# A change to a kernel

A Trainium2 kernel in raw Bass. Each change is traced through the code before it is run; then its result is given, and at the end why.

## The inputs

From the reference program:

~~~python
D_MODEL = 1024
BATCH = 1
SEQ = 512
DEPTH = 1
GRID_W = 64
CTX_LEN = 256
N_MIXERS = 4
MIX_WIDTH = D_MODEL
GROUP_WIDTH = MIX_WIDTH // N_MIXERS
HEAD_DIM = 64
NA_HEADS = GROUP_WIDTH // HEAD_DIM
FOURIER_HEADS = GROUP_WIDTH // HEAD_DIM
CONV_K = 3
POOL_WINDOWS = (2, 4, 8, 16)
POOL_GROUPS = len(POOL_WINDOWS)
POOL_GROUP = GROUP_WIDTH // POOL_GROUPS
WIN_ROWS = 8
WIN_COLS = 16
N_PROJ_CHUNKS = 8
IN_COLS = N_PROJ_CHUNKS * GROUP_WIDTH
N_EXPERTS = 16
N_EXPERT_GROUPS = 4
EXPERTS_PER_GROUP = N_EXPERTS // N_EXPERT_GROUPS
TOP_K = 2
MOE_HIDDEN = D_MODEL // 2
EPS = 1e-6
kernel_name = "hybrid_parallel_mixer_dit_block"
F32 = jnp.float32
_drawn_inputs = setup_inputs
def setup_inputs(seed: int = 0) -> dict:
    key = jax.random.key(seed)
    ks = jax.random.split(key, 22)
    nrm = lambda k, shape, s: jax.random.normal(k, shape, F32) * s
    return {
        "x": nrm(ks[0], (BATCH, SEQ, D_MODEL), 1.0),
        "c": nrm(ks[1], (BATCH, D_MODEL), 1.0),
        "ctx": nrm(ks[2], (BATCH, CTX_LEN, D_MODEL), 1.0),
        "c_ctx": nrm(ks[3], (D_MODEL,), 1.0),
        "ada_w": nrm(ks[4], (DEPTH, D_MODEL, 6 * D_MODEL), 0.5 * D_MODEL ** -0.5),
        "ada_b": nrm(ks[5], (DEPTH, 6 * D_MODEL), 0.02),
        "norm1_g": 1.0 + nrm(ks[6], (DEPTH, D_MODEL), 0.02),
        "norm2_g": 1.0 + nrm(ks[7], (DEPTH, D_MODEL), 0.02),
        "w_in": nrm(ks[8], (DEPTH, D_MODEL, IN_COLS), D_MODEL ** -0.5),
        "conv_w": nrm(ks[9], (DEPTH, CONV_K, GROUP_WIDTH), CONV_K ** -0.5),
        "pool_w": nrm(ks[10], (DEPTH, POOL_GROUPS, POOL_GROUP, POOL_GROUP), POOL_GROUP ** -0.5),
        "pool_scale": 1.0 + nrm(ks[11], (DEPTH, GROUP_WIDTH), 0.1),
        "na_rpb": nrm(ks[12], (DEPTH, NA_HEADS, 2 * WIN_ROWS - 1, 2 * WIN_COLS - 1), 0.1),
        "w_out": nrm(ks[13], (DEPTH, MIX_WIDTH, D_MODEL), MIX_WIDTH ** -0.5),
        "router_w": nrm(ks[14], (D_MODEL, N_EXPERTS), D_MODEL ** -0.5),
        "router_b": nrm(ks[15], (N_EXPERTS,), 0.01),
        "moe_w1": nrm(ks[16], (DEPTH, N_EXPERTS, D_MODEL, MOE_HIDDEN), D_MODEL ** -0.5),
        "moe_w3": nrm(ks[17], (DEPTH, N_EXPERTS, D_MODEL, MOE_HIDDEN), D_MODEL ** -0.5),
        "moe_w2": nrm(ks[18], (DEPTH, N_EXPERTS, MOE_HIDDEN, D_MODEL), MOE_HIDDEN ** -0.5),
        "final_g": 1.0 + nrm(ks[19], (D_MODEL,), 0.02),
    }
def setup_inputs(seed=0):
    import zlib
    import numpy as np
    out = dict(_drawn_inputs(seed))
    spreads = {}
    factors = {'norm1_g': 3.277,
     'pool_scale': 2.789,
     'na_rpb': 47.022,
     'final_g': 8.111,
     'norm2_g': 8.0,
     'router_b': 8.0}
    for name, (base, spread) in spreads.items():
        noise = np.random.default_rng([zlib.crc32(name.encode()), seed]).standard_normal(out[name].shape)
        drawn = base * np.exp(spread * noise) if base else spread * noise
        out[name] = __import__('jax').numpy.asarray(drawn.astype(out[name].dtype))
    for name, factor in factors.items():
        out[name] = (out[name] * factor).astype(out[name].dtype)
    return out
~~~

## The kernel

This version passes the check below. Parts that the changes do not touch are left out, as marked.

~~~python
from contextlib import ExitStack
import numpy as np
import concourse.bass as bass
from concourse import mybir
F32 = mybir.dt.float32
I32 = mybir.dt.int32
F32R = mybir.dt.float32r
BF16 = mybir.dt.bfloat16
ALU = mybir.AluOpType
ACT = mybir.ActivationFunctionType
AX = mybir.AxisListType.X
P = 128
D = 1024
N = 512
L = 256
KD = D // P
NT = N // P
LT = L // P
GW = 256
HD = 64
HEADS = GW // HD
ROWS, COLS = 8, 64
WIN_COLS = 16
RPB_R, RPB_C = 15, 31
NE = 16
GROUPS = 4
FF = 512
KF = FF // P
EPS = 1e-6
SCALE = HD ** -0.5
BIG = 1e30
OVER = 8
NB = NE + OVER
EMPTY = 4096
PAD_C = 16
TAB = 960
RUN = 48 * RPB_R
# ... lines 38 to 43 stand in the diff
          dft_seq, dft_head, pool_inv, out):
    h2_dram = nc.dram_tensor("h2_rows", (N, D), F32, kind="Internal").ap()
    y_dram = nc.dram_tensor("expert_rows", (NB * P, D), F32, kind="Internal").ap()
    tab_dram = nc.dram_tensor("bias_table", (HEADS, TAB), F32, kind="Internal").ap()
    base = (nc.sbuf_base + 31) // 32 * 32
    stack = ExitStack()
    with stack:
        def at(name, offset, shape, dt=F32):
            return nc.alloc_sbuf_tensor_at(name, shape, dt, offset=base + int(offset))
        def sem(name):
            return stack.enter_context(nc.semaphore(name))
        w1_sb = [at(f"w1_{b}", 48 * K1 * b, [P, KD, FF]) for b in range(2)]
        w3_sb = [at(f"w3_{b}", 48 * K1 * b + 16 * K1, [P, KD, FF]) for b in range(2)]
        w2_sb = [at(f"w2_{b}", 48 * K1 * b + 32 * K1, [P, KF, D]) for b in range(2)]
        ada = [at(f"ada_{i}", 16 * K1 * i, [P, KD, 512]) for i in range(4)]
        yT = at("yT", 0, [P, 8, N])
        av = at("av", 16 * K1, [P, 2, N])
        z = at("z", 20 * K1, [P, 2, N + 2])
        cv = at("cv", 25 * K1, [P, 2, N])
        s8 = at("s8", 29 * K1, [P, N + 16])
        up = at("up", 32 * K1, [P, 2, N + 16])
        s2 = at("s2", 36.5 * K1, [P, 2, N + 16])
        s4 = at("s4", 41 * K1, [P, 2, N + 16])
        zero = at("zero", 46 * K1, [P, 256])
        dft_sb = at("dft_sb", 48 * K1, [P, NT, N])
        bias = at("bias", 64 * K1, [P, HEADS, NSEG * 16, ROWS])
        raw = at("raw", 78 * K1, [P, HEADS, 48, RPB_R])
        sw = at("sw", 78 * K1, [P, 2, 384])
        pr = at("pr", 81 * K1, [P, 2, 640])
        pT = at("pT", 86 * K1, [P, 2, 640])
        tabpad = at("tabpad", 91 * K1, [HEADS, TAB])
        dpool = at("dpool", 91 * K1, [P, 2, N])
        win = [at(f"win_{i}", (96 + 8 * i) * K1, [P, KD, GW]) for i in range(4)]
# ... lines 77 to 79 left out
        hT_hi = at("hT_hi", 48 * K1, [P, KD, N], F32R)
        hT_lo = at("hT_lo", 160 * K1, [P, KD, N], F32R)
        win_hi = [at(f"win_hi_{i}", 12 * K1 * i, [P, KD, P], F32R) for i in range(2)]
# ... lines 83 to 93 left out
        rows = at("rows", 144 * K1, [P, 4, D])
        G1, SH2, SC2, G2 = range(4)
        hT = at("hT", 160 * K1, [P, KD, N])
# ... lines 97 to 105 left out
        xg = [at(f"xg_{b}", (160 + 4 * b) * K1, [P, D]) for b in range(2)]
# ... lines 107 to 130 left out
        ones = small("ones", [P, P])
# ... lines 132 to 148 left out
        idx = small("idx", [P, NB], I32)
        idx1 = [small(f"idx1_{b}", [P, 8], I32) for b in range(2)]
# ... lines 151 to 193 left out
        bank = [psum[:, i, :] for i in range(8)]
# ... lines 195 to 199 left out
        win_in = [sem(f"win_in{i}") for i in range(4)]
# ... lines 201 to 240 left out
        ada_dve = sem("ada_dve")
        rowsum_ok = sem("rowsum_ok")
        rows_act = sem("rows_act")
        kv_ok = sem("kv_ok")
# ... lines 245 to 248 left out
        h_hi_ok = sem("h_hi_ok")
        h_lo_dve = sem("h_lo_dve")
        h_lo_gp = sem("h_lo_gp")
        w_hi_ok = sem("w_hi_ok")
# ... lines 253 to 290 left out
        route_ok = sem("route_ok")
        slots_ok = sem("slots_ok")
        idx1_ok = sem("idx1_ok")
        gather_go = sem("gather_go")
        xg_in = [sem(f"xg_in{b}") for b in range(2)]
        xt_ok = sem("xt_ok")
# ... lines 297 to 305 left out
        x_lo_ok = sem("x_lo_ok")
        w3_hi_ok = sem("w3_hi_ok")
        w3_lo_ok = sem("w3_lo_ok")
        w2_hi_ok = [sem(f"w2_hi_ok{half}") for half in range(2)]
        w2_lo_ok = [sem(f"w2_lo_ok{half}") for half in range(2)]
        y0_ok = sem("y0_ok")
        y1_ok = sem("y1_ok")
        y0_copied = sem("y0_copied")
        y1_copied = sem("y1_copied")
        ysb_free = [sem(f"ysb_free{b}") for b in range(2)]
        gat_in = [[sem(f"gat_in{i}_{k}") for k in range(2)] for i in range(NT)]
        part_ok = sem("part_ok")
        x2_ok = sem("x2_ok")
        ss3_ok = sem("ss3_ok")
        root3_ok = sem("root3_ok")
        res_ok = sem("res_ok")
        out_done = sem("out_done")
        dve_step = sem("dve_step")
        block = stack.enter_context(nc.Block())
        ada_v = ada_w[0].rearrange("(k p) n -> p k n", p=P)
        win_v = w_in[0].rearrange("(k p) n -> p k n", p=P)
        wout_v = w_out[0].rearrange("(k p) n -> p k n", p=P)
        x_v = x[0].rearrange("(t p) d -> p t d", p=P)
        ctx_v = ctx[0].rearrange("(t p) d -> p t d", p=P)
        out_v = out[0].rearrange("(t p) d -> p t d", p=P)
        def row_of(ap, n, parts=P):
            return bass.AP(ap.tensor, ap.offset, [[0, parts], [1, n]])
        A_V, A_B, A_C, P_IN, Q_IN, K_IN, V_IN, F_IN = range(8)
        ORDER = [K_IN, V_IN, Q_IN, F_IN, P_IN, A_V, A_C, A_B]
        FILL = [(F_IN, 0), (F_IN, 1), (P_IN, 0), (P_IN, 1), (A_V, 0), (A_V, 1),
                (A_C, 0), (A_C, 1), (A_B, 0), (A_B, 1)]
        N_ACT_FILL = 6
# ... lines 338 to 344 stand in the diff
            return t.rearrange("p (c r) -> p r c", r=ROWS)
        def natural(t):
            return t.rearrange("p (r c) -> p r c", r=ROWS)
        @block.sync
        def _(sp):
            sp.dma_start(vec[0:8, :], c.rearrange("a (k p) -> (a k) p", p=P)).then_inc(vec_in, 16)
            sp.dma_start(vec[8:16, :], c_ctx.rearrange("(k p) -> k p", p=P)).then_inc(vec_in, 16)
            sp.dma_start(ctx_sb[:], ctx_v).then_inc(ctx_in, 16)
            for i in range(2):
                sp.dma_start(ada[i][:], ada_v[:, :, i * 512:(i + 1) * 512]).then_inc(ada_in[i], 16)
            sp.dma_start(vec[16:24, :], norm1_g.rearrange("a (k p) -> (a k) p", p=P)).then_inc(vec2_in, 16)
            sp.dma_start(vec[24:26, :], pool_scale.rearrange("a (k p) -> (a k) p", p=P)).then_inc(vec2_in, 16)
            sp.dma_start(vec[26:32, :], conv_w[0].rearrange("j (k p) -> (j k) p", p=P)).then_inc(vec2_in, 16)
            sp.dma_start(vec[32:48, :], ada_b[0, 0:2 * D].rearrange("(k p) -> k p", p=P)).then_inc(vec2_in, 16)
            for i in range(2):
                sp.dma_start(x1[:, 2 * i:2 * i + 2, :], x_v[:, 2 * i:2 * i + 2, :]).then_inc(x_in[i], 16)
                sp.dma_start(ada[2 + i][:], ada_v[:, :, (2 + i) * 512:(3 + i) * 512]).then_inc(ada_in[2 + i], 16)
            def load_win(i):
                n = ORDER[i]
                sp.dma_start(win[i % 4][:], win_v[:, :, n * GW:(n + 1) * GW]).then_inc(win_in[i % 4], 16)
            def load_ada(n):
                a = ADA_SLOT[n]
                if n < 8:
                    sp.wait_ge(ada_pe, n - 3)
                else:
                    sp.wait_ge(ada_dve, n - 7 if n < 11 else 6)
                sp.dma_start(ada[a][:], ada_v[:, :, n * 512:(n + 1) * 512]).then_inc(ada_in[a], 16)
            load_win(0)
            load_win(1)
            sp.wait_ge(rows_zero, 1)
            sp.dma_start(rows[0:1, :, :].rearrange("p a d -> p (a d)"),
# ... lines 376 to 379 left out
            for h in range(HEADS):
                sp.dma_start(raw[:, h].rearrange("p a b -> p (a b)"),
                             bass.AP(tab_dram.tensor, h * TAB,
# ... lines 383 to 393 left out
            sp.dma_start(rb[:], bass.AP(router_b.tensor, router_b.offset,
# ... lines 395 to 401 left out
            for i in range(4, 8):
                sp.wait_ge(*((kv_ok, (4, 10, 12)[i - 4]) if i < 7 else (pj_ok, 2)))
# ... lines 404 to 407 left out
            sp.wait_ge(kv_ok, 12)
# ... lines 409 to 433 left out
            sp.wait_ge(xg_in[0], 16)
            load_first(moe_w3, w3_sb, 1, w3_in)
            def load_expert(b, e, s):
                sp.wait_ge(h1_ok, s - 1)
                sp.dma_start(w1_sb[b][:], moe_w1[0, bass.ds(e, 1)].rearrange("a (k p) f -> p (a k) f", p=P)
                             ).then_inc(w1_in[b], 16)
                sp.wait_ge(h3_ok, s - 1)
                sp.dma_start(w3_sb[b][:], moe_w3[0, bass.ds(e, 1)].rearrange("a (k p) f -> p (a k) f", p=P)
                             ).then_inc(w3_in[b], 16)
                sp.wait_ge(y1_ok, s - 1)
                sp.dma_start(w2_sb[b][:], moe_w2[0, bass.ds(e, 1)].rearrange("a (k p) f -> p (a k) f", p=P)
# ... lines 445 to 448 left out
            sp.wait_ge(route_ok, 1)
            n_pairs = sp.value_load(ints[0:1, 8:9], min_val=0, max_val=OVER // 2) + NE // 2
            with sp.If(n_pairs > NE // 2):
                with sp.Fori(NE // 2, n_pairs) as i:
                    for b in range(2):
                        e = sp.value_load(ints[0:1, bass.ds(i * 2 + b - NE, 1)], min_val=0, max_val=NE - 1)
# ... lines 455 to 460 left out
        def _(gp):
# ... lines 462 to 474 left out
            gp.memset(rows[:].rearrange("p a d -> p (a d)"), 0.0).then_inc(rows_zero, 1)
            gp.memset(pw[:].rearrange("p a d -> p (a d)"), 0.0).then_inc(pw_zero, 1)
            link(gp.memset(ones[:], 1.0))
# ... lines 478 to 500 left out
            def low_w(n):
                i, cs_ = 3 + n // 2, slice((n % 2) * P, (n % 2 + 1) * P)
                gp.wait_ge(w_hi_ok, n + 1)
                gp.tensor_tensor(win_lo[i % 4][:, :, cs_], win[i % 4][:, :, cs_], win_hi[n % 2][:], ALU.subtract
                                 ).then_inc(w_lo_ok, 1)
            low_w(0)
            low_w(1)
            gp.wait_ge(kv_ok, 12)
            gp.wait_ge(h_hi_ok, 2)
            gp.tensor_tensor(hT_lo[:, 4:KD, :], hT[:, 4:KD, :], hT_hi[:, 4:KD, :], ALU.subtract).then_inc(h_lo_gp, 1)
            gp.wait_ge(ada_dve, 8)
            gp.memset(zero[:], 0.0).then_inc(zero_ok, 1)
            gp.memset(z[:, :, 0:1], 0.0)
            gp.memset(z[:, :, N + 1:N + 2], 0.0)
            gp.memset(up[:, :, 0:8], 0.0)
            gp.memset(up[:, :, N + 8:N + 16], 0.0).then_inc(pads_ok, 1)
            for n in range(2, len(FILL)):
                low_w(n)
            for i in (1, 3):
                gp.wait_ge(wo_hi_ok, i + 1)
                ks = slice(2 * i, 2 * i + 2)
                gp.tensor_tensor(wout_lo[:, ks, :], wout[:, ks, :], wout_hi[:, ks, :], ALU.subtract).then_inc(wo_lo_gp, 1)
            gp.wait_ge(o_ok, NU)
            gp.iota(pri4[:], [[0, NT], [-1, GROUPS]], base=GROUPS, channel_multiplier=0,
                    allow_small_or_imprecise_dtypes=True)
            gp.iota(pri16[:], [[0, NT], [-1, NE]], base=NE, channel_multiplier=0,
                    allow_small_or_imprecise_dtypes=True)
            gp.iota(eno[:], [[1, NE]], base=0, channel_multiplier=0, allow_small_or_imprecise_dtypes=True)
            gp.iota(iota_slot[:], [[1, P]], base=0, channel_multiplier=0, allow_small_or_imprecise_dtypes=True)
            gp.iota(iota_blk[:], [[1, NB]], base=0, channel_multiplier=0, allow_small_or_imprecise_dtypes=True)
            gp.iota(iota8[:], [[1, 8]], base=0, channel_multiplier=0, allow_small_or_imprecise_dtypes=True)
            gp.memset(cs[:, :, 0:8], 0.0)
            gp.iota(tok[:], [[0, 1]], base=0, channel_multiplier=1, allow_small_or_imprecise_dtypes=True)
            gp.iota(tok_chunk[:].rearrange("p (t k) -> p t k", k=2), [[1, NT], [0, 2]], base=-(EMPTY // P),
                    channel_multiplier=0, allow_small_or_imprecise_dtypes=True).then_inc(iota_ok, 1)
            gp.wait_ge(logit_ok, NT)
            gp.memset(xg[0][:], 0.0)
            link(gp.memset(xg[1][:], 0.0))
# ... lines 539 to 560 stand in the diff
            gp.sem_inc(gather_go, 1)
            for t in range(NT):
                for k in range(2):
                    gp.indirect_dma_start(ygat[:, t, k, :], None, y_dram,
                                          bass.IndirectOffsetOnAxis(ap=slot_idx[:, t, k:k + 1], axis=0)
                                          ).then_inc(gat_in[t][k], 16)
        @block.tensor
        def _(pe):
            pe.wait_ge(vec_in, 32)
            pe.wait_ge(ident_ok, 1)
            pe.transpose(bank[7][:, 0:16], vec[0:16, :], ident[0:16, 0:16]).then_inc(vecT_ok, 1)
            def turn_input(g):
                if g >= 5:
                    pe.wait_ge(tr_free, g - 4)
                for i in range(4):
                    if g < 4:
                        src = ctx_sb[:, i % 2, (2 * g + i // 2) * P:(2 * g + i // 2 + 1) * P]
                    else:
                        src = xn[:, i, (g - 4) * P:(g - 3) * P]
                    m = pe.transpose(bank[g % 5][:, i * P:(i + 1) * P], src, ident[:])
                m.then_inc(tr_ok, 1)
            def modulation(n):
                pe.wait_ge(ada_in[n], 16)
                if n >= 2:
                    pe.wait_ge(mrow_ok, n - 1)
                for k in range(KD):
                    m = pe.matmul(bank[6 + n % 2][0:2, :], cc[:, k, :], ada[n][:, k, :],
                                  start=(k == 0), stop=(k == KD - 1))
                m.then_inc(ada_pe, 1)
            def turn_mod(n):
                pe.wait_ge(mrow_ok, n + 1)
                if n == 0:
# ... lines 593 to 614 left out
            def kv_tile(n, make):
# ... lines 616 to 620 left out
                m.then_inc(kv_ok, 1)
                return m
            def channel_tile(slot_, half, src, width, ready=None):
                def make(b):
                    for k in range(KD):
                        if ready is not None:
                            pe.wait_ge(ready, k + 1)
                        m = pe.matmul(b[:, 0:width], win[slot_][:, k, half * P:(half + 1) * P],
# ... lines 629 to 631 left out
            def value_tile(slot_, lhs):
                def make(b):
                    for k in range(KD):
                        m = pe.matmul(b[:, 0:GW], lhs(k), win[slot_][:, k, :],
# ... lines 636 to 638 left out
            pe.wait_ge(win_in[0], 16)
            kv_tile(0, channel_tile(0, 0, hT, N, h_ok))
            kv_tile(1, channel_tile(0, 1, hT, N))
# ... lines 642 to 644 left out
            pe.wait_ge(win_in[1], 16)
            for t in range(LT):
                kv_tile(4 + t, value_tile(1, lambda k: hcT[:, k, t * P:(t + 1) * P]))
            for m_ in range(NT):
                kv_tile(6 + m_, value_tile(1, lambda k: hT[:, k, m_ * P:(m_ + 1) * P]))
            pe.wait_ge(win_in[2], 16)
            kv_tile(10, channel_tile(2, 0, hT, N))
            kv_tile(11, channel_tile(2, 1, hT, N))
            def fill(n):
# ... lines 654 to 663 left out
                if tile == 0:
                    pe.wait_ge((h_lo_dve, h_lo_gp)[part], 1)
                w_lo = win_lo[i % 4][:, :, half * P:(half + 1) * P]
                for k in range(4 * part, 4 * part + 4):
                    pe.matmul(bank[7][:], win_hi[half][:, k, :], hT_hi[:, k, :], start=(k == 0), stop=False)
                    pe.matmul(bank[7][:], win_hi[half][:, k, :], hT_lo[:, k, :], start=False, stop=False)
                    m = pe.matmul(bank[7][:], w_lo[:, k, :], hT_hi[:, k, :], start=False, stop=(k == KD - 1))
                if part == 1:
                    m.then_inc(pj_ok, 1)
            def scores(u):
                h, j = UNITS[u]
                m0, m1, _ = KEYS[j]
# ... lines 676 to 683 left out
            def values(u):
                h, j = UNITS[u]
                m0, m1, _ = KEYS[j]
# ... lines 687 to 694 left out
            def output(u):
                h, j = UNITS[u]
                m0, m1, _ = KEYS[j]
# ... lines 698 to 739 left out
            for h in range(2):
                for part, cols_ in ((0, slice(0, NC)), (1, slice(NC, N))):
# ... lines 742 to 748 left out
            pe.wait_ge(ada_dve, 8)
            def row_sum(n):
                pe.matmul(bank[n % 4][:], ones[:], rows[:, n // 2, (n % 2) * 512:(n % 2 + 1) * 512],
                          start=True, stop=True).then_inc(rowsum_ok, 1)
            for n in range(6):
                if n >= 4:
                    pe.wait_ge(rows_act, n - 3)
# ... lines 756 to 759 left out
            pe.wait_ge(rows_act, 6)
            def project(n):
# ... lines 762 to 764 left out
                for k in range(KD):
                    tc, cc_ = slice(t * P, (t + 1) * P), slice(half * 512, (half + 1) * 512)
# ... lines 767 to 780 left out
            def router(t):
                for k in range(KD):
                    if k % 4 == 0:
                        pe.wait_ge(h2T_ok, 2 * t + 1 + k // 4)
                    m = pe.matmul(bank[7][:, t * NE:(t + 1) * NE], h2T[:, k, t * P:(t + 1) * P], rw[:, k, :],
                                  start=(k == 0), stop=(k == KD - 1))
                m.then_inc(logit_ok, 1)
            for t in range(NT):
                project(2 * t)
                if t >= 1:
                    turn_h2(t - 1)
                project(2 * t + 1)
                if t >= 1:
                    router(t - 1)
            turn_h2(NT - 1)
            router(NT - 1)
            pe.wait_ge(x1_ok, 2 * NT)
            row_sum(6)
            row_sum(7)
            pe.wait_ge(prob_ok, 1)
            pe.wait_ge(sel_ok, 1)
            for t in range(NT):
                for i in range(t + 1):
                    pe.matmul(bank[7][:, t * NE:(t + 1) * NE], tri[:] if i == t else ones_b[:],
                              sel[:, i, :], start=(i == 0), stop=(i == t))
            for i in range(NT):
                m = pe.matmul(bank[7][:, NT * NE:(NT + 1) * NE], ones_b[:], sel[:, i, :],
                              start=(i == 0), stop=(i == NT - 1))
            m.then_inc(rank_ok, 1)
            pe.wait_ge(hot_ok, 1)
            for i in range(2 * NT):
# ... lines 812 to 817 stand in the diff
                pe.wait_ge(xg_in[b], i * 16 + 16)
                if not (isinstance(s, int) and s == 0):
                    pe.wait_ge(xt_copied, s)
                for k in range(KD):
                    m = pe.transpose(bank[k // 4][:, (k % 4) * P:(k % 4 + 1) * P], xg[b][:, k * P:(k + 1) * P], ident[:])
                m.then_inc(xt_ok, 1)
            def hidden1(b, s, i):
                pe.wait_ge(w1_in[b], i * 16 + 16)
                if not (isinstance(s, int) and s == 0):
                    pe.wait_ge(sg_ok, s)
                for k in range(KD):
                    m = pe.matmul(bank[2][:], xgT[:, k, :], w1_sb[b][:, k, :], start=(k == 0), stop=(k == KD - 1))
                m.then_inc(h1_ok, 1)
            def hidden3(b, s):
                pe.wait_ge(x_lo_ok, s + 1)
                if not (isinstance(s, int) and s == 0):
                    pe.wait_ge(he_ok, s)
                for k in range(KD):
                    if k % 4 == 0:
                        pe.wait_ge(w3_lo_ok, s * 2 + 1 + k // 4)
                    pe.matmul(bank[3][:], xgT_hi[:, k, :], w3_hi[:, k, :], start=(k == 0), stop=False)
                    pe.matmul(bank[3][:], xgT_hi[:, k, :], w3_lo[b][:, k, :], start=False, stop=False)
                    m = pe.matmul(bank[3][:], xgT_lo[:, k, :], w3_hi[:, k, :], start=False, stop=(k == KD - 1))
                m.then_inc(h3_ok, 1)
            def hidden_turned(b, s):
                pe.wait_ge(he_ok, s + 1)
                if not (isinstance(s, int) and s == 0):
                    pe.wait_ge(het_lo_ok, s)
                for k in range(KF):
                    m = pe.transpose(bank[4][:, k * P:(k + 1) * P], he[:, k * P:(k + 1) * P], ident[:])
                m.then_inc(het_ok, 1)
            def expert_out(b, s, half, copied, ok, first):
# ... lines 850 to 854 left out
                hs = slice(half * 512, (half + 1) * 512)
# ... lines 856 to 861 left out
            def block_(b, s, i, prev, prev_first):
                rows_in(b, s, i)
                if prev is not None:
# ... lines 865 to 868 left out
                if prev is not None:
# ... lines 870 to 876 left out
            last = n_pairs * 2 - 1
            expert_out(1, last, 0, y0_copied, y0_ok, False)
            expert_out(1, last, 1, y1_copied, y1_ok, False)
        @block.scalar
        def _(act):
# ... lines 882 to 885 left out
            def squares(t):
                src = ctx_sb[:, t, :] if t < LT else x1[:, t - LT, :]
                act.activation(hT[:, 2 * t:2 * t + 2, :].rearrange("p a n -> p (a n)") if t < LT
# ... lines 889 to 892 left out
                act.activation(stat[:, t, 2:3], stat[:, t, 0:1], ACT.Sqrt, bias=eps[:], scale=1.0 / D
                               ).then_inc(root_ok, 1)
            def input_copy(g):
                act.wait_ge(tr_ok, g + 1)
                b = bank[g % 5]
                if g < 4:
                    m = act.copy(hcT[:, 2 * g:2 * g + 2, :].rearrange("p a t -> p (a t)"), b)
                else:
                    m = act.copy(by_column(hT[:, g - 4, :]), natural(b))
                m.then_inc(tr_free, 1)
            def mod_copy(n):
                act.wait_ge(ada_pe, n + 1)
                act.copy(mod_rows[:, n, :], bank[6 + n % 2][0:2, :]).then_inc(mrow_ok, 1)
            act.wait_ge(ctx_in, 16)
            for t in range(LT):
                squares(t)
            for t in range(LT):
                root(t)
            for g in range(4):
                input_copy(g)
            mod_copy(0)
            act.wait_ge(x_in[0], 16)
            squares(2)
            squares(3)
            mod_copy(1)
            act.wait_ge(x_in[1], 16)
            squares(4)
            squares(5)
            for t in range(LT, LT + NT):
                root(t)
            mod_copy(2)
# ... lines 924 to 929 stand in the diff
                if n < 2:
                    m = act.copy(kT[:, n, :], b)
                elif n < 4:
                    m = act.copy(kcT[:, n - 2, :], b[:, 0:L])
                elif n < 6:
                    m = act.copy(vc_sb[:, n - 4, :], b[:, 0:GW])
                elif n < 10:
                    m = act.copy(v_sb[:, n - 6, :], b[:, 0:GW])
# ... lines 938 to 956 stand in the diff
                    fill_copy(n)
                if n + 2 < len(FILL):
                    high_w(n + 2)
            def fill_copy(n):
                piece, half = FILL[n]
                if n == 0:
                    act.wait_ge(ada_dve, 8)
                    act.wait_ge(pads_ok, 1)
                dst = {F_IN: fT[:, half, :], P_IN: up[:, half, 8:8 + N], A_V: av[:, half, :]}[piece]
                act.copy(natural(dst), by_column(bank[7])).then_inc(pj_act, 1)
            def expo(u):
                h, j = UNITS[u]
                w = (KEYS[j][1] - KEYS[j][0]) * P
                s = u % 2
                act.wait_ge(nm_ok, u + 1)
                if u >= 2:
                    act.wait_ge(pt_ok, u - 1)
                act.activation(pr[:, s, 0:w], sw[:, s, 0:w], ACT.Exp, bias=soft[:, s, 2:3],
                               accum_out=soft[:, s, 3:4])
                act.activation(pr[:, s, w:w + L], bank[2 * s + 1][:, 0:L], ACT.Exp, bias=soft[:, s, 2:3],
                               accum_out=soft[:, s, 4:5]).then_inc(ex_ok, 1)
            def pt_copy(u):
                h, j = UNITS[u]
                n = (KEYS[j][1] - KEYS[j][0] + LT) * P
                act.wait_ge(pt_ok, u + 1)
                if u >= 2:
                    act.wait_ge(o_ok, u - 1)
                act.copy(pT[:, u % 2, 0:n], psum[:, 4:6, :].rearrange("p a n -> p (a n)")[:, 0:n]
                         ).then_inc(pt_copied, 1)
            def high_wout(i):
                act.wait_ge(wout_in[i], 16)
# ... lines 988 to 990 left out
                act.copy(wout_hi[:, 2 * i:2 * i + 2, :].rearrange("p k n -> p (k n)"),
# ... lines 992 to 1014 left out
            for t in range(NT):
                act.wait_ge(fd_ok, t + 1)
                act.copy(fcs[:, t].rearrange("p a n -> p (a n)"), bank[t]).then_inc(fd_copied, 1)
# ... lines 1018 to 1021 left out
            for i in range(3):
                act.copy(yT_hi[:, 2 * i:2 * i + 2, :].rearrange("p k n -> p (k n)"),
                         yT[:, 2 * i:2 * i + 2, :].rearrange("p k n -> p (k n)")).then_inc(y_hi_ok, 1)
            for h in range(2):
                act.wait_ge(fn_ok, h + 1)
                act.copy(yT[:, 6 + h, 0:NC], bank[4 + h][:, 0:NC]).then_inc(fn_even, 1)
            def row_copy(n):
                act.wait_ge(rowsum_ok, n + 1)
                act.copy(rows[:, n // 2, (n % 2) * 512:(n % 2 + 1) * 512], bank[n % 4]).then_inc(rows_act, 1)
            for h in range(2):
# ... lines 1032 to 1034 left out
                act.copy(yT_hi[:, 6 + h, :], yT[:, 6 + h, :]).then_inc(y_hi_ok, 1)
# ... lines 1036 to 1044 left out
            def h2T_copy(t):
                for g in range(2):
                    act.wait_ge(h2tr_ok, 2 * t + g + 1)
                    act.copy(h2T[:, 4 * g:4 * g + 4, t * P:(t + 1) * P],
                             bank[4 + g].rearrange("p (k t) -> p k t", t=P)).then_inc(h2T_ok, 1)
            for t in range(NT):
# ... lines 1051 to 1057 left out
                act.dma_start(h2_dram[t * P:(t + 1) * P, :], h2[:, t % 2, :]).then_inc(h2_stored[t % 2], 16)
# ... lines 1059 to 1064 left out
            act.wait_ge(route_ok, 1)
            n_pairs = act.value_load(ints[0:1, 8:9], min_val=0, max_val=OVER // 2) + NE // 2
            def high_w2(b, s, half, used):
                if not (isinstance(s, int) and s == 0):
                    act.wait_ge(used, s)
                hs = slice(half * 512, (half + 1) * 512)
                act.copy(w2_hi[:, :, hs], w2_sb[b][:, :, hs]).then_inc(w2_hi_ok[half], 1)
            def block_(b, s, i, store):
# ... lines 1073 to 1075 left out
                for g in range(2):
                    act.copy(w3_hi[:, 4 * g:4 * g + 4, :].rearrange("p k f -> p (k f)"),
                             w3_sb[b][:, 4 * g:4 * g + 4, :].rearrange("p k f -> p (k f)")).then_inc(w3_hi_ok, 1)
                act.wait_ge(xt_copied, s + 1)
                act.copy(xgT_hi[:].rearrange("p k t -> p (k t)"), xgT[:].rearrange("p k t -> p (k t)")
# ... lines 1081 to 1090 left out
                act.copy(heT_hi[:].rearrange("p k t -> p (k t)"), bank[4]).then_inc(het_hi_ok, 1)
                if store is not None:
                    store_rows(1 - b, store)
                high_w2(b, s, 1, y1_ok)
            def store_rows(b, s):
                act.wait_ge(y1_copied, s + 1)
                act.dma_start(y_dram[bass.ds(s * P, P), :], ysb[b][:]).then_inc(ysb_free[b], 16)
            for b in range(2):
                act.sem_inc(ysb_free[b], 16)
# ... lines 1100 to 1112 left out
        def _(v):
# ... lines 1114 to 1148 left out
            for k in range(4):
                modulate(hT, k, 0).then_inc(h_ok, 1)
# ... lines 1151 to 1154 left out
            for k in range(4, KD):
                modulate(hT, k, 0).then_inc(h_ok, 1)
# ... lines 1157 to 1160 left out
            for n in range(4, 12):
                a = ADA_SLOT[n]
                v.wait_ge(ada_in[a], 16 * ADA_TURN[n])
                o = rows[:, (n - 4) // 2, (n % 2) * 512:(n % 2 + 1) * 512]
# ... lines 1165 to 1169 left out
                ins.then_inc(ada_dve, 1)
# ... lines 1171 to 1193 left out
                v.wait_ge(o_ok, NU // 2 * (g + 1))
                v.tensor_copy(yT[:, 4 + g, :].rearrange("p (r c) -> p c r", r=ROWS),
                              bank[6].rearrange("p (c r) -> p c r", r=ROWS)).then_inc(o_copied, 1)
            def pool_diff():
                W = N + 16
                v.wait_ge(pj_act, 4)
                v.wait_ge(pads_ok, 1)
                v.wait_ge(inv_in, 64)
                link(v.tensor_tensor(s2[:, :, 1:W], up[:, :, 1:W], up[:, :, 0:W - 1], ALU.add))
                link(v.tensor_tensor(s4[:, :, 2:W - 1], s2[:, :, 1:W - 2], s2[:, :, 3:W], ALU.add))
                link(v.tensor_tensor(s8[:, 4:W - 3], s4[:, 1, 2:W - 5], s4[:, 1, 6:W - 1], ALU.add))
                link(v.tensor_tensor(dpool[HD:P, 1, :], s8[HD:P, 4:4 + N], s8[HD:P, 12:12 + N], ALU.add))
                c0 = slice(8, 8 + N)
                v.tensor_tensor(dpool[0:HD, 0, :], s2[0:HD, 0, c0], inv[0:HD, 0, :], ALU.mult)
                v.tensor_tensor(dpool[HD:P, 0, :], s4[HD:P, 0, c0], inv[HD:P, 0, :], ALU.mult)
                v.tensor_tensor(dpool[0:HD, 1, :], s8[0:HD, c0], inv[0:HD, 1, :], ALU.mult)
                link(v.tensor_tensor(dpool[HD:P, 1, :], dpool[HD:P, 1, :], inv[HD:P, 1, :], ALU.mult))
                v.tensor_tensor(dpool[:], dpool[:], up[:, :, c0], ALU.subtract).then_inc(d_ok, 1)
            def conv_in(h):
                v.wait_ge(pj_ok, 7 + h)
                if h == 0:
                    v.wait_ge(pj_act, 6)
                    v.wait_ge(pads_ok, 1)
                v.tensor_tensor(natural(z[:, h, 1:1 + N]), by_column(bank[7]), natural(av[:, h, :]), ALU.mult).then_inc(pj_dve, 1)
            def conv(h):
                v.wait_ge(pj_dve, h + 1)
                link(v.tensor_scalar(cv[:, h, :], z[:, h, 0:N], cols[:, 26 + h:27 + h], None, ALU.mult))
                link(v.scalar_tensor_tensor(out=cv[:, h, :], in0=z[:, h, 1:1 + N], scalar=cols[:, 28 + h:29 + h],
                                            in1=cv[:, h, :], op0=ALU.mult, op1=ALU.add))
                link(v.scalar_tensor_tensor(out=cv[:, h, :], in0=z[:, h, 2:2 + N], scalar=cols[:, 30 + h:31 + h],
                                            in1=cv[:, h, :], op0=ALU.mult, op1=ALU.add))
# ... lines 1225 to 1230 stand in the diff
            nf = 0
            for u in range(NU + 2):
                while late and nf >= late[0][0]:
                    late.pop(0)[1]()
                if u == NU // 2 + 2:
                    head_pair(0)
# ... lines 1237 to 1247 stand in the diff
            head_pair(1)
            def low_y(i, n, first):
                v.wait_ge(y_hi_ok, i + 1)
                ks = slice(first, first + n)
                v.tensor_tensor(yT_lo[:, ks, :], yT[:, ks, :], yT_hi[:, ks, :], ALU.subtract).then_inc(y_lo_ok, 1)
            def fourier_out(h):
                v.wait_ge(fn_even, h + 1)
                even, odd = yT[:, 6 + h, 1:NC - 1], bank[4 + h][:, NC:N]
                link(v.tensor_tensor(yT[:, 6 + h, NC:N][:, ::-1], even, odd, ALU.subtract))
                v.tensor_tensor(even, even, odd, ALU.add).then_inc(fn_copied, 1)
            for i in (0, 2):
                v.wait_ge(wo_hi_ok, i + 1)
                ks = slice(2 * i, 2 * i + 2)
                v.tensor_tensor(wout_lo[:, ks, :], wout[:, ks, :], wout_hi[:, ks, :], ALU.subtract).then_inc(wo_lo_ok, 1)
            fourier_out(0)
            for i in range(3):
                low_y(i, 2, 2 * i)
            fourier_out(1)
            for h in range(2):
                low_y(3 + h, 1, 6 + h)
            v.wait_ge(n2g_in, 16)
            v.wait_ge(rows_act, 6)
            link(v.scalar_tensor_tensor(out=rows[:, SC2, :], in0=rows[:, SC2, :], scalar=1.0, in1=n2g[:],
                                        op0=ALU.add, op1=ALU.mult))
            def residual(n):
                t, half = n // 2, n % 2
                cs_ = slice(half * 512, (half + 1) * 512)
                v.wait_ge(wo_ok, n + 1)
                tmpv = rtmp[:, half, :]
                link(v.tensor_tensor(tmpv, bank[n % 4], rows[:, G1, cs_], ALU.mult))
                v.tensor_tensor(x1[:, t, cs_], x1[:, t, cs_], tmpv, ALU.add).then_inc(x1_ok, 1)
            def norm2(t):
# ... lines 1280 to 1287 left out
                for half in range(2):
                    cs_ = slice(half * 512, (half + 1) * 512)
                    link(v.scalar_tensor_tensor(out=h2[:, t % 2, cs_], in0=x1[:, t, cs_], scalar=st2[:, t, 4:5],
                                                in1=rows[:, SC2, cs_], op0=ALU.mult, op1=ALU.mult))
                    v.tensor_tensor(h2[:, t % 2, cs_], h2[:, t % 2, cs_], rows[:, SH2, cs_], ALU.add
# ... lines 1293 to 1352 left out
            link(v.tensor_tensor(off[:], run, ext[:], ALU.subtract))
            link(v.scalar_tensor_tensor(out=off[:], in0=off[:], scalar=float(NE - 1), in1=eno[:],
                                        op0=ALU.add, op1=ALU.subtract))
# ... lines 1356 to 1376 left out
            v.tensor_copy(idx[:], idx_f[:]).then_inc(route_ok, 1)
# ... lines 1378 to 1384 left out
            v.wait_ge(rows_act, 8)
            v.wait_ge(route_ok, 1)
            n_pairs = v.value_load(ints[0:1, 8:9], min_val=0, max_val=OVER // 2) + NE // 2
            def turned_rows(b, s):
                v.wait_ge(xt_ok, s + 1)
# ... lines 1390 to 1394 left out
            def low_w3(b, s):
                for g in range(2):
                    v.wait_ge(w3_hi_ok, s * 2 + 1 + g)
                    ks = slice(4 * g, 4 * g + 4)
                    v.tensor_tensor(w3_lo[b][:, ks, :], w3_sb[b][:, ks, :], w3_hi[:, ks, :], ALU.subtract
                                    ).then_inc(w3_lo_ok, 1)
            def low_rows(s):
                v.wait_ge(x_hi_ok, s + 1)
                v.tensor_tensor(xgT_lo[:], xgT[:], xgT_hi[:], ALU.subtract).then_inc(x_lo_ok, 1)
            def low_w2(b, s, half):
                v.wait_ge(w2_hi_ok[half], s + 1)
                hs = slice(half * 512, (half + 1) * 512)
                v.tensor_tensor(w2_lo[b][:, :, hs], w2_sb[b][:, :, hs], w2_hi[:, :, hs], ALU.subtract
                                ).then_inc(w2_lo_ok[half], 1)
            def low_hidden(s):
                v.wait_ge(het_hi_ok, s + 1)
                v.tensor_tensor(heT_lo[:].rearrange("p k t -> p (k t)"), bank[4],
                                heT_hi[:].rearrange("p k t -> p (k t)"), ALU.subtract).then_inc(het_lo_ok, 1)
            def gated(b, s):
                v.wait_ge(h3_ok, s + 1)
                v.wait_ge(sg_ok, s + 1)
                if not (isinstance(s, int) and s == 0):
                    v.wait_ge(het_ok, s)
                v.tensor_tensor(he[:], bank[3], sg[:], ALU.mult).then_inc(he_ok, 1)
            def expert_rows(b, s, i, half, ok, copied):
                v.wait_ge(ok, s + 1)
                if half == 0 and i is not None:
                    v.wait_ge(ysb_free[b], i * 16 + 16)
                cs_ = slice(half * 512, (half + 1) * 512)
                v.tensor_tensor(ysb[b][:, cs_], bank[5 + half], rows[:, G2, cs_], ALU.mult).then_inc(copied, 1)
            def block_(b, s, prev, prev_i):
                turned_rows(b, s)
                low_w3(b, s)
                if prev is not None:
                    expert_rows(1 - b, prev, prev_i, 0, y0_ok, y0_copied)
                low_rows(s)
                if prev is not None:
                    low_w2(1 - b, prev, 1)
                gated(b, s)
                low_w2(b, s, 0)
                if prev is not None:
                    expert_rows(1 - b, prev, prev_i, 1, y1_ok, y1_copied)
                low_hidden(s)
            block_(0, 0, None, None)
            block_(1, 1, 0, None)
            with v.Fori(1, n_pairs) as i:
# ... lines 1441 to 1448 stand in the diff
                    v.wait_ge(gat_in[t][k], 16)
                    ins = v.scalar_tensor_tensor(out=x1[:, t, :], in0=ygat[:, t, k, :], scalar=gate[:, t, k:k + 1],
                                                 in1=x1[:, t, :], op0=ALU.mult, op1=ALU.add)
                    if k == 0:
                        link(ins)
                ins.then_inc(x2_ok, 1)
            def result(t):
                v.wait_ge(root3_ok, t + 1)
                link(v.reciprocal(st2[:, t, 7:8], st2[:, t, 6:7]))
                v.scalar_tensor_tensor(out=ygat[:, t, 1, :], in0=x1[:, t, :], scalar=st2[:, t, 7:8], in1=fing[:],
                                       op0=ALU.mult, op1=ALU.mult).then_inc(res_ok, 1)
            v.wait_ge(fing_in, 16)
            for t in range(NT):
                add_rows(t)
                if t >= 1:
                    result(t - 1)
            result(NT - 1)
def constants():
    n = np.arange(N)
    turn = 2 * np.pi * (np.outer(n, n) % N) / N
    m = np.arange(HD)
    head = 2 * np.pi * (np.outer(m, m) % HD) / HD
    scale = 1 / np.sqrt(N * HD)
    dft_head = np.zeros((P, 2 * P))
    for h in range(2):
        dft_head[h * HD:(h + 1) * HD, h * HD:(h + 1) * HD] = np.cos(head) * scale
        dft_head[h * HD:(h + 1) * HD, P + h * HD:P + (h + 1) * HD] = -np.sin(head) * scale
    sizes = [np.minimum(n + w // 2, N) - np.maximum(n - w // 2, 0) for w in (2, 4, 8, 16)]
    return {
        "dft_seq": np.concatenate([np.cos(turn)[:, 0:NC], np.sin(turn)[:, 1:NC - 1]], axis=1).astype(np.float32),
        "dft_head": dft_head.astype(np.float32),
# ... lines 1480 to 1500 left out
~~~

## The check

Each version is built for the chip and then run in the instruction-level simulator with its race detector on. The run must end, and the outputs must be finite and agree with the reference within bounds. A version can fail by a data race, a semaphore race, a deadlock, NaN or inf, wrong values, a read of memory that it has not written, or a refusal by the build. The simulator fills memory that was never written with NaN and refuses most reads of bytes that still belong to an earlier tile.

## Change 1, to the kernel above

~~~diff
--- before.py
+++ after.py
@@ -38,6 +38,7 @@
 NSEG = 7
 KEYS = [(0, 2, 3), (0, 3, 0), (1, 4, 0), (2, 4, 5)]
 K1 = 1024
+WARM = 4
 NC = N // 2 + 1
 def build(nc, x, c, ctx, c_ctx, ada_w, ada_b, norm1_g, norm2_g, w_in, conv_w, pool_w, pool_scale,
           rpb_t, w_out, router_w, router_b, moe_w1, moe_w3, moe_w2, final_g,
@@ -338,7 +339,7 @@
         UNITS = [(2 * g + h, j) for g in range(2) for j in range(4) for h in range(2)]
         NU = len(UNITS)
         def fills(u):
-            return (0, 0) if u == 0 else (1, 1 - u % 2)
+            return (1, int(u % 5 == 2))
         ADA_SLOT = [n % 4 for n in range(11)] + [1]
         ADA_TURN = [ADA_SLOT[:n].count(ADA_SLOT[n]) + 1 for n in range(12)]
         def by_column(t):
@@ -539,22 +540,22 @@
             gp.wait_ge(route_ok, 1)
             for b in range(2):
                 gp.wait_ge(h2_stored[b], 16 * NT // 2)
+            def gather_rows(b, index):
+                gp.indirect_dma_start(xg[b][:], None, h2_dram,
+                                      bass.IndirectOffsetOnAxis(ap=index, axis=0),
+                                      bounds_check=N - 1, oob_is_err=False).then_inc(xg_in[b], 16)
+            def gather(b, s):
+                gp.wait_ge(xt_ok, s - 1)
+                gp.tensor_copy(idx1[b][:, 0:1], idx[:, bass.ds(s, 1)]).then_inc(idx1_ok, 1)
+                gp.wait_ge(idx1_ok, s - 1)
+                gp.sem_inc(gather_go, 1)
+                gather_rows(b, idx1[b][:, 0:1])
+            for b in range(2):
+                gather_rows(b, idx[:, b:b + 1])
             n_pairs = gp.value_load(ints[0:1, 8:9], min_val=0, max_val=OVER // 2) + NE // 2
-            def gather(b, s, i):
-                if i is not None:
-                    gp.wait_ge(xt_ok, s - 1)
-                gp.wait_ge(route_ok, 1)
-                gp.tensor_copy(idx1[b][:, 0:1], idx[:, bass.ds(s, 1)]).then_inc(idx1_ok, 1)
-                gp.wait_ge(idx1_ok, s + 1)
-                gp.sem_inc(gather_go, 1)
-                gp.indirect_dma_start(xg[b][:], None, h2_dram,
-                                      bass.IndirectOffsetOnAxis(ap=idx1[b][:, 0:1], axis=0),
-                                      bounds_check=N - 1, oob_is_err=False).then_inc(xg_in[b], 16)
-            for b in range(2):
-                gather(b, b, None)
             with gp.Fori(1, n_pairs) as i:
                 for b in range(2):
-                    gather(b, i * 2 + b, i)
+                    gather(b, i * 2 + b)
             gp.wait_ge(slots_ok, 1)
             gp.wait_ge(ysb_free[0], n_pairs * 16 + 16)
             gp.wait_ge(ysb_free[1], n_pairs * 16 + 16)
@@ -812,6 +813,8 @@
                 m = pe.matmul(bank[6][:, 0:2 * NB], hot_slot[:, i, :], hot_tok[:, i].rearrange("p a b -> p (a b)"),
                               start=(i == 0), stop=(i == 2 * NT - 1))
             m.then_inc(idxps_ok, 1)
+            for _ in range(WARM):
+                pe.matmul(bank[3][:], ones[:], rows[:, G2, 0:512], start=True, stop=True)
             pe.wait_ge(route_ok, 1)
             n_pairs = pe.value_load(ints[0:1, 8:9], min_val=0, max_val=OVER // 2) + NE // 2
             def rows_in(b, s, i):
@@ -924,6 +927,10 @@
             for g in range(4, 4 + KD):
                 input_copy(g)
             mod_copy(3)
+            def high_w(n):
+                i, cs_ = 3 + n // 2, slice((n % 2) * P, (n % 2 + 1) * P)
+                act.wait_ge(win_in[i % 4], 16 * (i // 4 + 1))
+                act.copy(win_hi[n % 2][:], win[i % 4][:, :, cs_]).then_inc(w_hi_ok, 1)
             for n in range(12):
                 act.wait_ge(kv_ok, n + 1)
                 b = bank[n % 6]
@@ -938,19 +945,16 @@
                 else:
                     m = act.activation(qT[:, n - 10, :], b, ACT.Copy, scale=SCALE)
                 m.then_inc(kv_free, 1)
+                if n == 10:
+                    act.wait_ge(ada_dve, 5)
+                    high_w(0)
+                    high_w(1)
                 if n == 7:
                     act.wait_ge(h_ok, KD)
                     act.wait_ge(ada_dve, 4)
                     for i in range(2):
                         act.copy(hT_hi[:, 4 * i:4 * i + 4, :].rearrange("p k n -> p (k n)"),
                                  hT[:, 4 * i:4 * i + 4, :].rearrange("p k n -> p (k n)")).then_inc(h_hi_ok, 1)
-            def high_w(n):
-                i, cs_ = 3 + n // 2, slice((n % 2) * P, (n % 2 + 1) * P)
-                act.wait_ge(win_in[i % 4], 16 * (i // 4 + 1))
-                act.copy(win_hi[n % 2][:], win[i % 4][:, :, cs_]).then_inc(w_hi_ok, 1)
-            act.wait_ge(ada_dve, 5)
-            high_w(0)
-            high_w(1)
             def tile_done(n):
                 act.wait_ge(pj_ok, n + 1)
                 if n < N_ACT_FILL:
@@ -1225,6 +1229,9 @@
             def conv_out(h):
                 v.wait_ge(pj_ok, 9 + h)
                 v.tensor_tensor(natural(yT[:, h, :]), by_column(bank[7]), natural(cv[:, h, :]), ALU.mult).then_inc(pj_dve, 1)
+            v.wait_ge(kv_ok, 12)
+            v.wait_ge(h_hi_ok, 1)
+            v.tensor_tensor(hT_lo[:, 0:4, :], hT[:, 0:4, :], hT_hi[:, 0:4, :], ALU.subtract).then_inc(h_lo_dve, 1)
             v.wait_ge(bias_ok, HEADS)
             late = [(8, pool_diff), (14, lambda: conv_in(0)), (16, lambda: (conv_in(1), conv(0), conv(1))),
                     (18, lambda: conv_out(0)), (20, lambda: conv_out(1))]
@@ -1237,11 +1244,6 @@
                 if u < NU:
                     softmax_bias(u)
                     softmax_norm(u)
-                if u == 0:
-                    v.wait_ge(kv_ok, 12)
-                    v.wait_ge(h_hi_ok, 1)
-                    v.tensor_tensor(hT_lo[:, 0:4, :], hT[:, 0:4, :], hT_hi[:, 0:4, :], ALU.subtract
-                                    ).then_inc(h_lo_dve, 1)
                 nf = min(20, nf + sum(fills(u)))
             while late:
                 late.pop(0)[1]()
@@ -1441,8 +1443,8 @@
                 block_(0, i * 2, i * 2 - 1, i - 1)
                 block_(1, i * 2 + 1, i * 2, i)
             last = n_pairs * 2 - 1
+            low_w2(1, last, 1)
             expert_rows(1, last, n_pairs - 1, 0, y0_ok, y0_copied)
-            low_w2(1, last, 1)
             expert_rows(1, last, n_pairs - 1, 1, y1_ok, y1_copied)
             def add_rows(t):
                 for k in range(2):
~~~

### Trace

1. Hunks in order.
 - `WARM = 4` is a new constant.
 - `fills(u)` sets how many half-fills go in unit u.
 - gpsimd gathers: the first two read `idx[:, b:b+1]` directly. Later ones keep `idx1`, with `idx1_ok` thresholds lowered by 2. `gather_go` receives two fewer increments.
 - Tensor: four matmuls into `bank[3]` from `ones` and `rows[:, G2, 0:512]` before `route_ok`.
 - Scalar: `high_w(0)`, `high_w(1)` move from after n = 11 to after the n = 10 copy.
 - Vector: the `hT_lo` first half moves ahead of `bias_ok`.
 - Vector tail: `low_w2(1, last, 1)` moves ahead of `expert_rows` half 0.

2. `fills` by hand. NU = 16. Old totals by unit end: 0, 1, 3, 4, 6, ... New: u0 1, u1 2, u2 4, u3 5, u4 6, u5 7, u6 8, u7 10, u8 11, u9 12, u10 13, u11 14, u12 16, u13 17, u14 18, u15 19, u16 20. Does DVE meet each fill in time?
 - `pool_diff` (8) runs at the start of u = 7, when four fills are due, matching `pj_act` 4.
 - `conv_in(0)` (14) runs at u = 12, and fill 7 is then issued in u = 12 (parts 15, 16).
 - The entry at 16 runs at u = 13, before part 17.
 - `conv_out(0)` runs at u = 15, before part 19, and `conv_out(1)` at u = 17.
 Every threshold is reached exactly, so no fill begins a unit before its bank 7 consumer. The PE and ACT loops that call `fills` are among the left-out lines. DVE's loop runs to NU + 2, where the sum reaches 20, and its `while late` drains the rest.

3. Unit 0 now has a half-fill. Tile 0 waits `h_lo_dve`. Could DVE be stuck waiting for PE's unit 0 first? The moved subtract sits before the loop and waits `kv_ok` 12 and `h_hi_ok` 1, neither of which needs a DVE softmax. The tile-11 matmul uses bank 11 % 6 = 5, whose previous user is tile 5, so `kv_ok` 12 does not need the late ACT copies. No cycle.

4. The moved subtract writes `hT_lo` at 160 KiB, the same bytes as `hT`. Readers of `hT` chunks 0 to 3 are the kv tiles (closed by `kv_ok` 12) and ACT's `hT_hi` copy (closed by `h_hi_ok` 1). Both waits moved with it.

5. ACT's `high_w` after n = 10. `win_hi` is 8·128·4 = 4 KiB each, at 0 to 4 and 12 to 16 KiB, inside `ada[0]`. The last use of slot 0 is n = 8 (10 uses slot 2, 11 uses slot 1), so `ada_dve` 5 covers it. DVE reaches that count in its own n = 4..11 loop, fed by `load_ada`; nothing printed there needs ACT's n = 11 copy. `win[3]` is guarded by `win_in[3]` 16.

6. A consequence: gpsimd's `low_w(0)` may now run before `kv_ok` 12. It writes `win_lo[3]`, whose address is in left-out lines. Tile 11 reads `win[2]` and `hT`; the slot-wise indexing of `win_lo` matches `win`, and `load_win` recycles slot 3 only after `pj_ok` 2. No printed overlap.

7. Gathers. Slots 0 and 1 read `idx` after `route_ok`, which is carried by `v.tensor_copy(idx[:], idx_f[:])`. The operand `[P, 1]` has the form of the later `slot_idx[:, t, k:k + 1]`. The `xg` memsets precede them with a `link` on the second. `h2_stored` waits cover the source rows. At s = 2 the copy raises `idx1_ok` to 1 and the wait is 1; at s = 3 both are 2; at the last s = 2·n_pairs − 1 both are s − 1. Rewriting `idx1[b]` at s is ordered by `xt_ok` s − 1, since PE turned that buffer only after `xg_in`. `gather_go` ends at 2·n_pairs − 1 instead of 2·n_pairs + 1; no printed line waits on it.

8. Tail: `low_w2(1, last, 1)` waits `w2_hi_ok[1]`, which ACT gives after `y1_ok` = last, i.e. after the previous block's half-1 product. That needs nothing from `expert_rows(..., last)`. ACT's preceding `store_rows` needs `y1_copied` for the previous block, issued earlier on DVE. Order is free to change.

9. The warm-up matmuls: `pe.matmul(bank[3][:], ones[:], rows[:, G2, 0:512], ...)`. Operands are legal, and the width of 512 fp32 fills one bank. Who uses those bytes just before?
 - `row_sum(6)` writes bank 2, and `row_copy(6)` on ACT writes `rows[:, 3, 0:512]`, exactly the new moving operand.
 - `row_sum(7)` writes bank 3, and `row_copy(7)` on ACT reads bank 3, exactly the new output.
 Both copies announce themselves on `rows_act` (7, then 8). So the warm-up needs `rows_act` ≥ 8 in its past.

10. What does PE wait on between `row_sum(7)` and the warm-up? `prob_ok` 1, `sel_ok` 1, `hot_ok` 1, and no `rows_act`. The only printed wait for 8 is DVE's `v.wait_ge(rows_act, 8)`, which stands after `v.tensor_copy(idx[:], idx_f[:]).then_inc(route_ok, 1)`. That copy comes after PE's `idxps_ok` result, so `hot_ok` was raised well before DVE checks `rows_act`. Even `route_ok` would not carry it.

11. Could `prob_ok` carry it, if ACT raised it after the two copies? The lines holding ACT's work there (1059 to 1064) are left out, so its place relative to the copies is not shown. Printed lines give no such order. In the earlier kernel the next bank 3 writer was `hidden3`, behind `x_lo_ok`, which DVE raises after `rows_act` 8; the new writer has no such guard. The Trainium skill's PSUM page says two engines on one bank × quadrant at once collide and that software must guard with semaphores; ACT reading bank 3 against PE writing it is such a pair.

12. Weighing. Steps 2 to 8 close, apart from left-out loops. Step 9 leaves two unordered pairs on printed evidence: PE's read of `rows[:, G2, 0:512]` against ACT's write, and PE's write of bank 3 against ACT's read. The forecast is a data race reported there; the doubt is whether an unseen `prob_ok` increment follows the row copies on ACT.

Verdict before the run: it fails with a data race (chance of passing: 43 in 100).

### Result

The version failed with a data race.

~~~text
RaceCondition: Single-core race (core 0)
READ(rows_103) without proper synchronization with prior op WRITE(rows_103) which is Activation instruction #156, but this READ is only synchronized with Activation instructions through #155.
Prior Instruction I-2475 : ACT TensorCopy wait:S[rowsum_ok]>=7 out=[dt.float32@rows_103_set+3072:[[4096, 128], [1, 512]]] in=[dt.float32@psum_set+1024:[[4096, 128], [1, 512]]]  update:S[rows_act]++1
Current Instruction I-1744 :  PE Matmult out=[dt.float32@psum_set+1536:[[4096, 128], [1, 512]]] in=[dt.float32@rows_103_set+3072:[[4096, 128], [1, 512]], dt.float32@ones_134_set:[[128, 128], [1, 128]]] start_tensor_calc=True stop_tensor_calc=True tile_size=(128, 128) tile_position=(0, 0) 
~~~

## Trying a fix

Steps 9 and 10 found it: I-1744 is the first warm-up matmul, reading `rows_103` at 3072; I-2475 is `row_copy(6)`, Activation #156, while PE's order ends at #155. PE must wait for `rows_act` 8, which also covers the bank 3 read by `row_copy(7)`.

~~~diff
--- before.py
+++ after.py
@@ -814,4 +814,5 @@
                               start=(i == 0), stop=(i == 2 * NT - 1))
             m.then_inc(idxps_ok, 1)
+            pe.wait_ge(rows_act, 8)
             for _ in range(WARM):
                 pe.matmul(bank[3][:], ones[:], rows[:, G2, 0:512], start=True, stop=True)
~~~

Count 8 follows both row copies, so PE's read of `rows[:, G2, 0:512]` and its write of bank 3 are ordered. The copies need `rowsum_ok` 7 and 8, which PE gives much earlier, and they likely sit before ACT's `route_ok` wait, so no cycle is expected. Eight is the final count. The remaining doubt is a later fault that the run had not reached, in the direct `idx` gathers or the reordered tail; both traced clean. Chance of passing: 88 in 100.

The patched version passed the check.

The run confirms the missing wait: `pe.wait_ge(rows_act, 8)` removes the race and ends without deadlock, though the patched version was not run on a chip. It cures the fault rather than quieting the check, and count 8 rather than 7 is needed for bank 3. Given up is any overlap of the warm-up with the two row copies. That these precede ACT's `route_ok` wait was a guess at left-out lines. The other hunks were not tested alone.

## Why change 1 failed

The rule, which comes from the message, is that a cross-engine read needs a wait covering the very instruction that wrote the bytes, not merely an earlier one on that engine. Before the change, DVE's `v.wait_ge(rows_act, 8)` protected both its own reads of `rows[:, G2, ...]` and, through `x_lo_ok`, the bank 3 write of `hidden3`.

A stale read alone would hurt little on a chip, as the product is discarded. An overlap on bank 3 is, by the Trainium skill's PSUM page, a collision in which the reader mostly gets wrong data, and an early overwrite loses the second half of the G2 sum. A chip can therefore be harmed (not run).

The trace in hindsight. Steps 9 and 10 decided it and hold. The message names the first of their two pairs; the bank 3 pair was not reported, but PE's order ends at Activation #155, short of `row_copy(7)` too if that copy follows `row_copy(6)`, as the `rowsum_ok` counts suggest (the calls are left out), and the wait for 8 in the patched version covers both. The doubt in step 11, whether `prob_ok` follows the copies, is settled by the message: no wait on PE's queue before the warm-up reaches the first copy. Steps 2, 3, 6 and 11 rested partly on left-out lines, as did step 10's claim that the `idx` copy follows `idxps_ok`.

To carry over. When filler matmuls are added between existing phases, treat their operand and output bank as real accesses: find, on other engines, the last writer of the operand and the last writer and reader of the output bank, and check that a wait already on the TensorE queue covers those instructions, not merely earlier ones on that engine.
